# A change to a kernel

A Trainium2 kernel in Tile. Each change is traced through the code before it is run; then its result is given, and at the end why.

## The inputs

From the reference program:

~~~python
D_MODEL = 1024
BATCH = 1
SEQ = 256
DEPTH = 2
HEAD_DIM = 64
ROPE_DIM = HEAD_DIM // 4
ROPE_THETA = 500000.0
NORM_EPS = 1e-6
NEG_INF = -1e30
FORCE_SCORE = 1e6
MOBA_HEADS = D_MODEL // (2 * HEAD_DIM)
MOBA_BLOCK = 256
MOBA_TOPK = 3
MOBA_QCHUNK = 32
DIFF_HEADS = D_MODEL // (4 * HEAD_DIM)
DIFF_VDIM = 2 * HEAD_DIM
DIFF_QCHUNK = 128
MOBA_W = MOBA_HEADS * HEAD_DIM
DIFF_QK_W = DIFF_HEADS * 2 * HEAD_DIM
DIFF_V_W = DIFF_HEADS * DIFF_VDIM
EVEN_IN = 3 * MOBA_W + 2 * DIFF_QK_W + DIFF_V_W
EVEN_MIX = MOBA_W + DIFF_V_W
NSA_HEADS = D_MODEL // HEAD_DIM
NSA_GROUP = 4
NSA_KV_HEADS = NSA_HEADS // NSA_GROUP
CMP_BLOCK = 32
CMP_STRIDE = 16
CMP_HIDDEN = 256
SLC_BLOCK = 64
SLC_TOPN = 16
WINDOW = 512
NSA_QCHUNK = 16
NSA_Q_W = NSA_HEADS * HEAD_DIM
NSA_KV_W = NSA_KV_HEADS * HEAD_DIM
ODD_IN = NSA_Q_W + 6 * NSA_KV_W + 3 * NSA_HEADS
ODD_MIX = NSA_Q_W
MOE_GROUPS = 4
MOE_PER_GROUP = 4
MOE_EXPERTS = MOE_GROUPS * MOE_PER_GROUP
MOE_TOPK = 2
MOE_FF = 256
DEPTH_2 = 1
def setup_inputs(seed=0):
    out = dict(first_inputs(seed))
    for name, value in second_inputs(seed + 1).items():
        if name != "x":
            out[name + "_2"] = value
    return out
def setup_inputs(seed=0):
    import zlib
    import numpy as np
    out = dict(_drawn_inputs(seed))
    spreads = {}
    factors = {'norm1_g': 8.0,
     'norm2_g': 3.541,
     'ev_lambda': 8.0,
     'ev_subln_g': 6.379,
     'od_cmp_pos': 5.244,
     'od_cmp_b1': 8.0,
     'od_cmp_b2': 27.39,
     'moe_bg': 6.619,
     'moe_be': 8.0,
     'b_mod_2': 3.979,
     'conv_b_2': 5.006,
     'd_skip_2': 5.72,
     'ssd_norm_w_2': 6.205,
     'forget_b_2': 25.776,
     'b_router_group_2': 18.442,
     'b_router_expert_2': 56.318,
     'ln2_b_2': 2.822}
    for name, (base, spread) in spreads.items():
        noise = np.random.default_rng([zlib.crc32(name.encode()), seed]).standard_normal(out[name].shape)
        drawn = base * np.exp(spread * noise) if base else spread * noise
        out[name] = jnp.asarray(drawn.astype(out[name].dtype))
    for name, factor in factors.items():
        out[name] = (out[name] * factor).astype(out[name].dtype)
    return out
~~~

## The kernel

This version passes the check below. Parts that the changes do not touch are left out, as marked.

~~~python
import math
from contextlib import ExitStack, contextmanager
import concourse.bass as bass
import concourse.tile as tile
from concourse import mybir
from concourse.masks import make_identity
from concourse._compat import with_exitstack
F32 = mybir.dt.float32
F32R = mybir.dt.float32r
BF16 = mybir.dt.bfloat16
I32 = mybir.dt.int32
AF = mybir.ActivationFunctionType
OP = mybir.AluOpType
AX = mybir.AxisListType
ET = mybir.EngineType
P = 128
D = 1024
NT = 2
KB = D // P
HD = 64
NE = 16
CAP = 64
NEG = -1e30
NORM_EPS = 1e-6
LN_EPS = 1e-5
ALPHA = 2.0 ** 0.25
LAMBDA_INIT = 0.8 - 0.6
MORE_MAX = NT * P * 2 // (CAP + 1)
EXTRA_AT = 8
MIX_CAP = (10, 22, 34)
MOE_AT = (14, 27, 36)
LATER_AT = 12
GN = 4
ADA_PE = range(36)
NRING = 9
NLATE = 4
LATE_END = 4
GELU_C = math.sqrt(2.0 / math.pi)
@with_exitstack
def transformer_kernel(ctx: ExitStack, tc: tile.TileContext, A, out, stages=None):
    nc = tc.nc
    PE, ACT, DVE, POOL = nc.tensor, nc.scalar, nc.vector, nc.gpsimd
    def on(s):
        return stages is None or s in stages
    cp = ctx.enter_context(tc.tile_pool(name="cp", bufs=1))
    ring = ctx.enter_context(tc.tile_pool(name="ring", bufs=NRING))
    keep = ctx.enter_context(tc.tile_pool(name="keep", bufs=1))
    ps = ctx.enter_context(tc.tile_pool(name="ps", bufs=1, space=bass.MemoryType.PSUM))
    class Phase:
        pool = None
        def tile(self, *a, **k):
            return self.pool.tile(*a, **k)
    wk = Phase()
    @contextmanager
    def phase(name):
        with tc.tile_pool(name=name, bufs=1) as p:
            wk.pool = p
            yield
            wk.pool = None
    def f32(ap):
        return ap.bitcast(F32)
    def mm(o, l, r, start, stop):
        return PE.matmul(o, l, r, start=start, stop=stop, skip_group_check=True)
    def psA(name="pa"):
        return ps.tile([P, 512], F32, tag="pa", name=name, bufs=4)
    def psB(name="pb"):
        return ps.tile([P, 512], F32, tag="pb", name=name, bufs=4)
    def big(shape, dt=F32, name="big"):
        return keep.tile(shape, dt, tag="b8", name=name, bufs=5)
    def mid(shape, dt=F32, name="mid"):
        return wk.tile(shape, dt, tag="b4", name=name, bufs=NMID[0])
    def sml(shape, dt=F32, name="sml"):
        return keep.tile(shape, dt, tag="s", name=name, bufs=6)
    def row(name="row"):
        return keep.tile([P, 512], F32, tag="row", name=name, bufs=3)
    def tiny(shape, dt=F32, name="tiny"):
        return keep.tile(shape, dt, tag="tiny", name=name, bufs=20)
    NMID, NPR = [4], [3]
    late = [0]
    def rtile(name):
        if late[0]:
            late[0] += 1
            if (late[0] - 2) % (NRING + NLATE) >= NRING:
                return wk.tile([P, 2048], F32, tag="w2", name=name, bufs=NLATE)
        return ring.tile([P, 2048], F32, tag="w", name=name)
    def wtile(src, a, b, name="w"):
        step = 2048 // b
        out = []
        for a0 in range(0, a, step):
            n = min(step, a - a0)
            v = rtile(name)[:, :n * b].rearrange("p (a b) -> p a b", b=b)
            nc.sync.dma_start(v, src[:, a0:a0 + n])
            out += [v[:, j] for j in range(n)]
        return out
    ident = cp.tile([P, P], F32, name="ident")
    make_identity(nc, ident)
    identb = cp.tile([P, P], BF16, name="identb")
# ... lines 98 to 100 left out
    maskq = cp.tile([P, P], BF16, name="maskq")
    DVE.tensor_scalar(maskq, diff, 0.0, NEG, op0=OP.is_gt, op1=OP.mult)
    maskt = cp.tile([P, P], BF16, name="maskt")
    DVE.tensor_scalar(maskt, diff, 0.0, NEG, op0=OP.is_lt, op1=OP.mult)
    uinc = cp.tile([P, P], F32, name="uinc")
    DVE.tensor_scalar(uinc, diff, 0.0, None, op0=OP.is_ge)
    ustr = cp.tile([P, P], BF16, name="ustr")
    DVE.tensor_scalar(ustr, diff, 0.0, None, op0=OP.is_gt)
    ones = cp.tile([P, P], F32, name="ones")
    DVE.memset(ones, 1.0)
    mhalf = cp.tile([P, 1], F32, name="mhalf")
    DVE.memset(mhalf, -0.5)
    onesb = cp.tile([P, P], BF16, name="onesb")
    DVE.memset(onesb, 1.0)
    iota_c = cp.tile([P, CAP], F32, name="iota_c")
    POOL.iota(iota_c, pattern=[[1, CAP]], base=0, channel_multiplier=0, allow_small_or_imprecise_dtypes=True)
    iota_e = cp.tile([P, NE], F32, name="iota_e")
    POOL.iota(iota_e, pattern=[[1, NE]], base=0, channel_multiplier=0, allow_small_or_imprecise_dtypes=True)
    more = NT * P // CAP - 1
    iota_x = cp.tile([P, NE, more], F32, name="iota_x")
    POOL.iota(iota_x, pattern=[[-more, NE], [-1, more]], base=NE * more, channel_multiplier=0,
              allow_small_or_imprecise_dtypes=True)
    thr = cp.tile([P, NE, more], F32, name="thr")
    POOL.iota(thr, pattern=[[0, NE], [CAP, more]], base=CAP, channel_multiplier=0,
              allow_small_or_imprecise_dtypes=True)
    rank4 = cp.tile([P, 4], F32, name="rank4")
    POOL.iota(rank4, pattern=[[-1, 4]], base=4, channel_multiplier=0, allow_small_or_imprecise_dtypes=True)
    x = cp.tile([P, NT, D], F32, name="x")
    cT = {}
    def load_c(key, q):
        r = tiny([P, KB], name="craw" + key)
        q.dma_start(r, A[key].rearrange("o (p kb) -> p (o kb)", kb=KB))
        th = tiny([P, KB], name="cth" + key)
        ACT.activation(th, r, AF.Tanh, scale=0.5)
        DVE.scalar_tensor_tensor(th, th, 1.0, r, op0=OP.add, op1=OP.mult)
        t = cp.tile([P, KB, 32], F32, name="ct" + key)
        POOL.memset(t, 0.0)
        DVE.tensor_scalar(t[:, :, 0], th, 0.5, None, op0=OP.mult)
        cT[key] = t
    load_c("c", nc.sync)
    bcol = cp.tile([P, 3, 6, KB], F32, name="bcol")
    gcol = cp.tile([P, 2, 2, KB], F32, name="gcol")
    brow = cp.tile([48, P], F32, name="brow")
    def load_bias(l):
        b = A["ada_b"][l] if l < 2 else A["b_mod_2"][0]
        nc.scalar.dma_start(bcol[:, l], b.rearrange("(v p kb) -> p v kb", v=6, kb=KB))
        for a in range(2):
            nc.scalar.dma_start(brow[16 * l + 8 * a:16 * l + 8 * a + 8],
                                b[(3 * a + 2) * D:(3 * a + 3) * D].rearrange("(j d) -> j d", d=P))
    load_bias(0)
    for i in range(2):
        nc.scalar.dma_start(gcol[:, i], A[("norm1_g", "norm2_g")[i]].rearrange("l (p kb) -> p l kb", kb=KB))
    for t in range(NT):
        nc.scalar.dma_start(x[:, t], A["x"][0, t * P:(t + 1) * P])
    rope = cp.tile([P, NT, 2, 16], F32, name="rope")
    prm = cp.tile([P, P], F32, name="prm")
    convw = cp.tile([P, 80], F32, name="convw")
    wr = cp.tile([P, 3, KB, 20], F32, name="wr")
    br = cp.tile([P, 3, 20], F32, name="br")
    prm_r = sml([P, P], name="prm_r")
    DVE.memset(prm_r, 0.0)
    def load_rest():
        nc.scalar.dma_start(rope, A["rope"].rearrange("(t p) a b -> p t a b", p=P))
        load_c("c_2", nc.scalar)
        load_bias(1)
        load_bias(2)
        nc.scalar.dma_start(prm_r[0:64], A["conv_w_2"][0].rearrange("j (cb p) -> (j cb) p", p=P))
        nc.scalar.dma_start(prm_r[64:80], A["conv_b_2"][0].rearrange("(cb p) -> cb p", p=P))
        nc.scalar.dma_start(prm_r[80:88], A["ssd_norm_w_2"][0].rearrange("(cb p) -> cb p", p=P))
        nc.scalar.dma_start(prm_r[88:120], A["od_cmp_pos"][0].rearrange("k (j h) d -> (k j) (h d)", h=2))
        nc.scalar.dma_start(prm_r[120:121], A["ev_subln_g"])
        nc.scalar.dma_start(prm_r[121:122, 0:64], A["od_cmp_b2"][0, 0:1])
        nc.scalar.dma_start(prm_r[121:122, 64:128], A["od_cmp_b2"][0, 0:1])
        for l in range(3):
            for c0, c1, w, b in ((0, 4, "moe_wg", "moe_bg"), (4, 20, "moe_we", "moe_be")) if l < 2 else \
                    ((0, 4, "w_router_group_2", "b_router_group_2"), (4, 20, "w_router_expert_2", "b_router_expert_2")):
                i = l if l < 2 else 0
                nc.scalar.dma_start(wr[:, l, :, c0:c1], A[w][i].rearrange("(p kb) n -> p kb n", kb=KB))
                nc.scalar.dma_start(br[:, l, c0:c1], A[b][i].partition_broadcast(P))
        pp = psB("pprm")
        PE.transpose(pp[:, :P], prm_r, ident)
        DVE.tensor_copy(prm, pp[:, :P])
        DVE.tensor_scalar(convw, prm[:, 0:80], 0.5, None, op0=OP.mult)
    tasks = []
    def ada_w(l):
        return A["ada_w"][l] if l < 2 else A["w_mod_2"][0]
    def gemv(l, v, hf):
        c0 = v * D + hf * 512
        wt = wtile(ada_w(l)[:, c0:c0 + 512].rearrange("(p kb) n -> p kb n", kb=KB), KB, 512, name="wada")
        acc = row("acc")
        c = cT["c" if l < 2 else "c_2"]
        if done[0] in ADA_PE:
            p = psB("pgemv")
            for k in range(2):
                for j in range(4):
                    mm(p[32 * j:32 * j + 32], c[:, 2 * j + k], wt[2 * j + k], k == 0, k == 1)
            ACT.activation(acc, p, AF.Copy)
        else:
            DVE.tensor_scalar(acc, wt[0], c[:, 0, 0:1], None, op0=OP.mult)
            for kb in range(1, KB):
                DVE.scalar_tensor_tensor(acc, wt[kb], c[:, kb, 0:1], acc, op0=OP.mult, op1=OP.add)
        return acc
    def mod_cols(l, v, name, finish):
        t = cp.tile([P, KB], F32, name="mc" + name)
        def half(hf):
            acc = gemv(l, v, hf).rearrange("q (p kb) -> q kb p", kb=KB)
            p = psB("pmod")
            s = slice(64 * hf, 64 * hf + 64)
            for kb in range(KB):
                mm(p[s, kb:kb + 1], acc[:, kb], ones[:, 0:1], True, True)
            finish(t[s], p[s, :KB], s)
        for hf in range(2):
            tasks.append(lambda hf=hf: half(hf))
        return t
    def mod_shift(l, v, name):
        return mod_cols(l, v, name, lambda o, p, s: DVE.tensor_add(o, p, bcol[s, l, v]))
    def mod_scale(l, v, i, name):
        def finish(o, p, s):
            DVE.scalar_tensor_tensor(o, p, 1.0, bcol[s, l, v], op0=OP.add, op1=OP.add)
            if l < 2:
                DVE.tensor_mul(o, o, gcol[s, i, l])
        return mod_cols(l, v, name, finish)
    def mod_gate(l, v, name, plus):
        out_ = {}
        def half(hf):
            if hf == 0:
                out_["g"] = keep.tile([P, D], F32, tag="gate", name="gate" + name, bufs=2)
            acc = gemv(l, v, hf)
            p = psB("pgate")
            s = slice(hf * 512, (hf + 1) * 512)
            r = 16 * l + 8 * ((v - 2) // 3) + 4 * hf
            mm(p, ones, acc, True, False)
            for j in range(4):
                mm(p[:, j * P:(j + 1) * P], ident[0:48, r + j:r + j + 1].to_broadcast([48, P]), brow, False, j == 3)
            ACT.activation(out_["g"][:, s], p, AF.Copy, bias=plus)
        for hf in range(2):
# ... lines 237 to 240 left out
    def fill(n=1):
        while n > 0 and tasks and done[0] < cap[0]:
            tasks.pop(0)()
            done[0] += 1
            n -= 1
    def fill_to(n):
        cap[0] = max(cap[0], n)
        fill(n - done[0])
    def pow_rstd(o, i, scale, eps):
        DVE.tensor_scalar(o, i, scale, eps, op0=OP.mult, op1=OP.add)
        POOL.tensor_tensor(o, o, mhalf[:, 0:1].to_broadcast(o.shape) if len(o.shape) == 2 else mhalf[:, 0:1, None].to_broadcast(o.shape),
                           op=OP.pow)
    def rms_stats(src):
        ss = tiny([P, NT, 2], name="ss")
        for hf in range(2):
            for t in range(NT):
                ACT.activation(row("junk"), src[:, t, hf * 512:(hf + 1) * 512], AF.Square,
                               accum_out=ss[:, t, hf:hf + 1])
        r = tiny([P, NT], name="rstd")
        DVE.tensor_add(r, ss[:, :, 0], ss[:, :, 1])
        pow_rstd(r, r, 1.0 / D, NORM_EPS)
        return r, None
# ... lines 263 to 275 left out
    def stats(src, kind):
        return (rms_stats if kind == "rms" else ln_stats)(src)
# ... lines 278 to 292 left out
    def split_to(hi, lo, src, eng=None):
        ACT.activation(hi, src, AF.Copy)
        DVE.tensor_sub(lo, src, f32(hi))
    def transposed(xn, k2, ps_):
        p = ps_("ptr")
        for j in range(2):
            for t in range(NT):
                PE.transpose(p[:, j * 256 + t * P: j * 256 + (t + 1) * P], xn[:, t, 2 * k2 + j], ident)
        return p
# ... lines 302 to 320 left out
    def split_w(wv, n, name="ws"):
        hi = keep.tile([P, 512], F32R, tag="whi", name=name + "h", bufs=3)[:, :n]
        lo = keep.tile([P, 512], F32R, tag="wlo", name=name + "l", bufs=3)[:, :n]
        ACT.activation(hi, wv, AF.Copy)
        DVE.tensor_sub(lo, wv, f32(hi))
        return hi, lo
    def projA(h, src, n, kbs, k0=0):
        hi, lo = h
        wt = wtile(src[:, k0:], kbs - k0, n)
        if k0:
            wt = wtile(src[:, :k0], k0, n) + wt
        pt = [psA(f"pA{t}") for t in range(NT)]
        order = [(k0 + i) % kbs for i in range(kbs)]
        for kb in order:
            wh, wl = split_w(wt[kb], n)
            for t in range(NT):
                ts_ = slice(t * P, (t + 1) * P)
                mm(pt[t][:, :n], hi[:, kb, ts_], wh, kb == order[0], False)
                mm(pt[t][:, :n], hi[:, kb, ts_], wl, False, False)
                mm(pt[t][:, :n], lo[:, kb, ts_], wh, False, kb == order[-1])
        return pt
    def projB(h, src, n, small=False):
        hi, lo = h
        if small:
            wv = wk.tile([P, KB, 48], F32, tag="wsm", name="wsm", bufs=1)[:, :, :n]
            for c0, s in src:
                nc.sync.dma_start(wv[:, :, c0:c0 + s.shape[2]], s)
            wt = [wv[:, kb] for kb in range(KB)]
        else:
            wt = wtile(src, KB, n)
        nb = (n + P - 1) // P
        pt = [psA(f"pB{m}")[:, :256] for m in range(nb)]
        for kb in range(KB):
            wh, wl = split_w(wt[kb], n)
            for m in range(nb):
                c = slice(m * P, min(n, (m + 1) * P))
                mo = pt[m][0:c.stop - c.start]
                mm(mo, wh[:, c], hi[:, kb], kb == 0, False)
                mm(mo, wh[:, c], lo[:, kb], False, False)
                mm(mo, wl[:, c], hi[:, kb], False, kb == KB - 1)
        return [pt[m][0:min(P, n - m * P)] for m in range(nb)]
    def w_cols(w, c0, n):
        return w[:, c0:c0 + n].rearrange("(p kb) n -> p kb n", kb=KB)
    def w_nat(w, c0, n):
        return w[:, c0:c0 + n].rearrange("(kb p) n -> p kb n", p=P)
    def out_proj(oT, w, kbs, evac, k0=0):
        for hf in range(2):
            pt = projA(oT, w_nat(w, hf * 512, 512), 512, kbs, k0)
            for t in range(NT):
                evac(t, hf, pt[t])
    def resid(gate_, alpha):
        def f(t, hf, p):
            gate = gate_()
            s = slice(hf * 512, (hf + 1) * 512)
            tmp = row("rtmp")
            DVE.tensor_mul(tmp, p, gate[:, s])
            if alpha == 1.0:
                (POOL if t == 0 else DVE).tensor_add(x[:, t, s], x[:, t, s], tmp)
            else:
                DVE.scalar_tensor_tensor(x[:, t, s], x[:, t, s], alpha, tmp, op0=OP.mult, op1=OP.add)
        def all_(t, hf, p):
            if t is not None:
                return f(t, hf, p)
            for hf in range(2):
                for t in range(NT):
                    f(t, hf, p[t][hf])
        return all_
    def apply_rope(v, t, nh):
        T = v[:, :nh, 0:16]
        a = wk.tile([P, 16, 16], F32, tag="ropa", name="ropa", bufs=1)[:, :nh]
        b = wk.tile([P, 16, 16], F32, tag="ropb", name="ropb", bufs=1)[:, :nh]
        cos = rope[:, t, 0][:, None, :].to_broadcast([P, nh, 16])
        nsin = rope[:, t, 1, 0:8][:, None, :].to_broadcast([P, nh, 8])
        psin = rope[:, t, 1, 8:16][:, None, :].to_broadcast([P, nh, 8])
        POOL.tensor_mul(a, T, cos)
        POOL.tensor_mul(b[:, :, 0:8], T[:, :, 8:16], nsin)
        POOL.tensor_mul(b[:, :, 8:16], T[:, :, 0:8], psin)
        POOL.tensor_add(T, a, b)
    def evac_qk(pt, dst, nh, scale, rope_n):
        for t in range(NT):
            ACT.activation(dst[:, t], pt[t][:, :nh * HD].rearrange("p (h d) -> p h d", d=HD), AF.Copy, scale=scale)
            if rope_n:
                apply_rope(dst[:, t], t, rope_n)
    def evac_v(pt, dst, n):
        for t in range(NT):
            DVE.tensor_copy(dst[:, t], pt[t][:, :n])
    def pair_T(src, npair, name, dst=None):
        if dst is None:
            dst = mid([P, npair, NT * P], name=name)
        for i in range(0, npair, 2):
            p = psB("pqk")
            m = min(2, npair - i)
            for j in range(m):
                for t in range(NT):
                    PE.transpose(p[:, j * 256 + t * P: j * 256 + (t + 1) * P],
                                 src[:, t, 2 * (i + j):2 * (i + j) + 2].rearrange("p h d -> p (h d)"), ident)
            if (i // 2) % 2 == 0:
                ACT.activation(dst[:, i:i + m], p[:, :m * 256].rearrange("p (a b) -> p a b", b=256), AF.Copy)
            else:
                DVE.tensor_copy(dst[:, i:i + m], p[:, :m * 256].rearrange("p (a b) -> p a b", b=256))
        return dst
    def softmax_pair(qa, ka, normalise=True):
        pr = wk.tile([P, 2, 384], F32, tag="pr", name="pr", bufs=NPR[0])
# ... lines 424 to 439 left out
    def scale_p(pr, h, s0, s1):
        DVE.tensor_scalar(pr[:, h, 0:P], pr[:, h, 0:P], s0, None, op0=OP.mult)
        DVE.tensor_scalar(pr[:, h, P:384], pr[:, h, P:384], s1, None, op0=OP.mult)
    evn = [0]
    def prob_T(prh):
        p = psB("ppt")
        for j in range(3):
            PE.transpose(p[:, j * P:(j + 1) * P], prh[:, j * P:(j + 1) * P], ident)
        d = wk.tile([P, 384], F32, tag="prT", name="prT", bufs=4)
        evn[0] += 1
        if evn[0] % 2:
            ACT.activation(d, p[:, :384], AF.Copy)
        else:
            DVE.tensor_copy(d, p[:, :384])
        return d
    def pv(o, v, prT, start=True, stop=True):
        mm(o[:, 0:256], v(0), prT[:, 0:256], start, False)
        mm(o[:, P:256], v(1), prT[:, 256:384], False, stop)
    def pipelined(n, start, finish, ahead):
        got = {}
        for i in range(n + ahead):
            if i < n:
                got[i] = start(i)
            if i >= ahead:
                finish(i - ahead, got.pop(i - ahead))
    def attn_heads(npair, qa, ka, v, oh, ol, i0, after=None, ahead=1):
        def start(i):
            return softmax_pair([qa(2 * i), qa(2 * i + 1)], [ka(2 * i), ka(2 * i + 1)])
        def finish(i, got):
            pr, ri = got
            if after:
                after(i)
            po = psB("po")
            for h in range(2):
                scale_p(pr, h, ri[:, 0, h:h + 1], ri[:, 1, h:h + 1])
                prT = prob_T(pr[:, h])
                pv(po[h * HD:(h + 1) * HD], lambda t, hh=2 * i + h: v(t, hh), prT)
            split_to(oh[:, i0 + i], ol[:, i0 + i], po[:, :256])
        pipelined(npair, start, finish, ahead)
    def moe(l, kind, sc, sh, W, ff, gate, alpha, need, later=None):
        fb = ff // P
        wsc = wk.tile([P, KB, 20], F32, tag="wsc", name="wsc", bufs=1)
        DVE.tensor_mul(wsc, wr[:, l], sc[:, :, None].to_broadcast([P, KB, 20]))
        p = psB("pcst")
        for kb in range(KB):
            mm(p[:, 0:20], sh[:, kb:kb + 1].to_broadcast([P, P]), wr[:, l, kb], kb == 0, kb == KB - 1)
        if kind == "ln":
            for kb in range(KB):
                mm(p[:, 32:52], ones, wsc[:, kb], kb == 0, kb == KB - 1)
        cst = wk.tile([P, 2, 20], F32, tag="cst", name="cst", bufs=1)
        DVE.tensor_add(cst[:, 0], p[:, 0:20], br[:, l])
        if kind == "ln":
            DVE.tensor_copy(cst[:, 1], p[:, 32:52])
# ... lines 493 to 502 left out
        for kb in range(KB):
# ... lines 504 to 520 left out
        def first_of(v, m, oh):
            c = tiny([P, NT, 4], name="fo")
            DVE.tensor_tensor(c, v, m[:, :, None].to_broadcast([P, NT, 4]), op=OP.is_ge)
            DVE.tensor_mul(c, c, rank4[:, None, :].to_broadcast([P, NT, 4]))
            cm = tiny([P, NT], name="fom")
            DVE.tensor_reduce(cm, c, axis=AX.X, op=OP.max)
            DVE.tensor_tensor(oh, c, cm[:, :, None].to_broadcast([P, NT, 4]), op=OP.is_equal)
        gl = lg[:, :, 0:4]
        gm = tiny([P, NT], name="gm")
        DVE.tensor_reduce(gm, gl, axis=AX.X, op=OP.max)
# ... lines 531 to 538 left out
        DVE.tensor_reduce(m1, elg, axis=AX.X, op=OP.max)
# ... lines 540 to 542 left out
        DVE.scalar_tensor_tensor(el2, oh1, NEG, elg, op0=OP.mult, op1=OP.add)
        m2 = tiny([P, NT], name="m2")
        DVE.tensor_reduce(m2, el2, axis=AX.X, op=OP.max)
# ... lines 546 to 562 left out
        G = big([P, NT, NE * CAP], F32R, name="G")
        def slots(e0, n):
            for t in range(NT):
                DVE.tensor_tensor(G[:, t, e0 * CAP:(e0 + n) * CAP].rearrange("p (e c) -> p e c", c=CAP),
                                  iota_c[:, None, :].to_broadcast([P, n, CAP]),
                                  posm[:, t, e0:e0 + n, None].to_broadcast([P, n, CAP]), op=OP.is_equal)
        slots(0, GN)
        over = wk.tile([P, NE, more], F32, tag="over", name="over", bufs=1)
# ... lines 571 to 580 left out
        DVE.tensor_reduce(gw, ge, axis=AX.X, op=OP.add)
# ... lines 582 to 613 left out
        def slot_w(g, e, o, p):
            for t in range(NT):
                mm(p[0:CAP, o:o + 1], f32(g(t)), combf[:, t, e:e + 1], t == 0, t == NT - 1)
        def weights(e):
            def of(n, k):
                v = W[n][e]
                if len(v.shape) == 3:
                    v = v.rearrange("o a b -> (o a) b")
                return v.rearrange("(p k) n -> p k n", k=k)
            return [(of(n, k), k, c) for n, k, c in (("gate", KB, ff), ("up", KB, ff), ("down", fb, D))]
        def loaded(e):
            return [wtile(*a, "we") for a in weights(e)]
        def loaded_late(e):
            def one(src, k, c):
                n, have = 1024 // c, {}
                def get(i):
                    if i // n not in have:
                        v = wk.tile([P, 2048], F32, tag="w2", name="wx", bufs=NLATE)[:, :n * c]
                        v = v.rearrange("p (a b) -> p a b", b=c)
                        nc.scalar.dma_start(v, src[:, i // n * n:i // n * n + n])
                        have[i // n] = v
                    return have[i // n][:, i % n]
                return get
            return [one(*a) for a in weights(e)]
        def up_part(w, xg):
            ph = psB("ph")
            for kb in range(KB):
                mm(ph[0:64, :ff], xg(kb), w[0](kb), kb == 0, kb == KB - 1)
                mm(ph[64:128, :ff], xg(kb), w[1](kb), kb == 0, kb == KB - 1)
            return ph
        def act_part(ph, csi):
            gp, up = ph[0:64, :ff], ph[64:128, :ff]
            th = row("th")[0:CAP, :ff]
            ACT.activation(th, gp, AF.Tanh, scale=0.5)
            DVE.scalar_tensor_tensor(th, th, 1.0, gp, op0=OP.add, op1=OP.mult)
            a = wk.tile([CAP, 512], F32, tag="act", name="act", bufs=1)[:, :ff]
            DVE.scalar_tensor_tensor(a, th, csi, up, op0=OP.mult, op1=OP.mult)
            return a
        def slots_T(g):
            p = psB("pS")
            for t in range(NT):
                PE.transpose(p[0:CAP, t * P:(t + 1) * P], f32(g(t)), ident)
            S = wk.tile([P, NT * P], F32R, tag="S", name="S", bufs=3)
            ACT.activation(S[0:CAP], p[0:CAP, :256], AF.Copy)
            DVE.tensor_copy(S[CAP:P], f32(S[0:CAP]))
            return S
        def act_T(a):
            pT = psB("paT")
            av = a.rearrange("q (p f) -> q f p", f=fb)
            for f in range(fb):
                PE.transpose(pT[:, f * CAP:(f + 1) * CAP], av[:, f], ident[:CAP, :CAP])
            aT = wk.tile([P, 4 * CAP], F32, tag="aT", name="aT", bufs=2)[:, :fb * CAP]
            ACT.activation(aT, pT[:, :fb * CAP], AF.Copy)
            return aT
        def down_part(w, aT):
            py = psB("py")
            for f in range(fb):
                for hf in range(2):
                    mm(py[64 * hf:64 * hf + 64], aT[:, f * CAP:(f + 1) * CAP], w[2](f)[:, hf * 512:(hf + 1) * 512],
                       f == 0, f == fb - 1)
            y = [keep.tile([P, 512], F32R, tag=("whi", "wlo")[hf], name=f"y{hf}", bufs=3) for hf in range(2)]
            for hf in range(2):
                s, o = slice(64 * hf, 64 * hf + 64), slice(64 - 64 * hf, 128 - 64 * hf)
                ACT.activation(y[hf][s], py[s], AF.Copy)
                DVE.tensor_sub(y[hf][o], py[s], f32(y[hf][s]))
            return y
        def scatter(S, y, first, last):
            for t in range(NT):
                for hf in range(2):
                    mm(yacc[t][hf], S[:, t * P:(t + 1) * P], y[hf], first, last)
        def extra():
            top = tiny([P, 1], name="xtop")
            DVE.tensor_reduce(top, over.rearrange("p e b -> p (e b)"), axis=AX.X, op=OP.max)
            this = wk.tile([P, NE, more], F32, tag="xthis", name="xthis", bufs=1)
# ... lines 688 to 691 left out
            def pick(o, v):
                tmp = tiny([P, NE], name="xpick")
                DVE.tensor_mul(tmp, v, eoh)
                DVE.tensor_reduce(o, tmp, axis=AX.X, op=OP.add)
# ... lines 696 to 705 left out
            Gb = wk.tile([P, NT, CAP], F32R, tag="Gb", name="Gb", bufs=1)
# ... lines 707 to 723 left out
            for t in range(NT):
                mm(p[0:CAP, 0:1], f32(Gb[:, t]), cc[:, t:t + 1], t == 0, t == NT - 1)
            cb = tiny([CAP, 1], name="csb")
            DVE.tensor_scalar(cb, p[0:CAP, 0:1], 0.5, None, op0=OP.mult)
            S = slots_T(lambda t: Gb[:, t])
            a = act_part(up_part(w, lambda kb: xb[:, kb]), cb)
            scatter(S, down_part(w, act_T(a)), False, False)
        cs = tiny([CAP, NE], name="cs")
        def slot_ws(e0, n):
            p = psB("pcs")
            for e in range(e0, e0 + n):
                slot_w(lambda t: G[:, t, e * CAP:(e + 1) * CAP], e, e, p)
            DVE.tensor_scalar(cs[:, e0:e0 + n], p[0:CAP, e0:e0 + n], 0.5, None, op0=OP.mult)
# ... lines 737 to 742 left out
        for e in range(NE + 2):
# ... lines 744 to 753 left out
            if e < NE:
                S = slots_T(lambda t: G[:, t, e * CAP:(e + 1) * CAP])
# ... lines 756 to 767 left out
                late[0] = 0
            if e == LATER_AT and later:
                later()
            if e == EXTRA_AT:
                n = nc.values_load(nover_i[0:1, 0:1], engines=(ET.PE, ET.Activation, ET.DVE, ET.SP))
                for i in range(MORE_MAX):
                    with tc.If(n > i):
                        extra()
        fill_to(need)
        resid(gate, alpha)(None, None, yacc)
    def first_moe(l):
        moe(l, "rms", m[l]["sc2"], m[l]["sh2"],
            dict(gate=A["moe_w_gate"][l], up=A["moe_w_up"][l], down=A["moe_w_down"][l]), 256, m[l]["g2"], 1.0,
            12 * l + 12)
    def even_mixer(h, gate):
        w = A["ev_w_in"][0]
        lp = sml([P, 4, 64], name="lp")
        nc.sync.dma_start(lp, A["ev_lambda"].partition_broadcast(P).rearrange("p o a b -> p (o a) b"))
        lpr = sml([P, 2, 64], name="lpr")
        lpv = lp.rearrange("p (a b) d -> p a b d", b=2)
        DVE.tensor_mul(lpr, lpv[:, :, 0], lpv[:, :, 1])
        le = tiny([P, 2], name="le")
        DVE.tensor_reduce(le, lpr, axis=AX.X, op=OP.add)
        ACT.activation(le, le, AF.Exp)
        nlam = tiny([P, 1], name="nlam")
        DVE.tensor_sub(nlam, le[:, 1:2], le[:, 0:1])
        DVE.tensor_scalar(nlam, nlam, LAMBDA_INIT, None, op0=OP.subtract)
        def proj(c):
            return projA(h, w_cols(w, c * 512, 512), 512, KB)
        def hd(T):
            return lambda n: T[64 * (n % 2):64 * (n % 2) + 64, n // 2]
        oh = big([P, KB, NT * P], F32R, name="oTh")
        ol = big([P, KB, NT * P], F32R, name="oTl")
        qb = mid([P, NT, 8, HD], name="qb")
        pt = proj(3)
        load_rest()
        evac_qk(pt, qb, 8, 0.125, 8)
        fill()
        kb = mid([P, NT, 8, HD], name="kb")
        evac_qk(proj(4), kb, 8, 1.0, 8)
        fill()
        qT2 = pair_T(qb, 4, "qT2")
        kT2 = pair_T(kb, 4, "kT2")
        q2, k2 = hd(qT2), hd(kT2)
        vb = mid([P, NT, 512], name="vb")
        evac_v(proj(5), vb, 512)
        fill()
        ob = mid([P, NT, 4, P], name="ob")
        late = {}
        def between(i):
            if i == 0:
                late["qa"] = mid([P, NT, 8, HD], name="qa")
                evac_qk(proj(0), late["qa"], 8, 0.125, 8)
                fill()
            if i == 1:
                late["ka"] = mid([P, NT, 8, HD], name="ka")
                evac_qk(proj(1), late["ka"], 8, 1.0, 8)
                fill()
            if i == 2:
                late["qT"] = pair_T(late["qa"], 4, "qT")
                late["kT"] = pair_T(late["ka"], 4, "kT")
                late["va"] = mid([P, NT, 512], name="va")
                evac_v(proj(2), late["va"], 512)
                fill()
        def d_start(i):
            return softmax_pair([q2(2 * i), q2(2 * i + 1)], [k2(2 * i), k2(2 * i + 1)])
        def d_finish(i, got):
            pr, ri = got
            between(i)
            rl = tiny([P, 2], name="rl")
            DVE.tensor_scalar(rl, ri[:, :, 1], nlam, None, op0=OP.mult)
            scale_p(pr, 1, rl[:, 0:1], rl[:, 1:2])
            DVE.scalar_tensor_tensor(pr[:, 0, 0:P], pr[:, 0, 0:P], ri[:, 0, 0:1], pr[:, 1, 0:P],
                                     op0=OP.mult, op1=OP.add)
# ... lines 842 to 873 left out
    def odd_mixer(h, gate):
        w = A["od_w_in"][0]
        pg = projB(h, [(0, w_cols(w, 2560, 48))], 48, small=True)[0]
        gT = wk.tile([48, 256], F32, tag="gT", name="gT", bufs=1)
        ACT.activation(gT, pg, AF.Tanh, scale=0.5)
        gt = wk.tile([P, NT, 48], F32, tag="gtk", name="gtk", bufs=1)
# ... lines 880 to 883 left out
        gv = gt.rearrange("p t (h c) -> p t h c", c=3)
        def proj(c):
            return projA(h, w_cols(w, c * 512, 512), 512, KB)
        def dup_T(src, nh, evac):
            for i in range(0, nh, 2):
                p = psB("pdup")
                for j in range(2):
                    for t in range(NT):
                        PE.transpose(p[0:HD, j * 256 + t * P:j * 256 + (t + 1) * P], src[:, t, i + j], ident)
                evac(i, p[0:HD].rearrange("p (a b) -> p a b", b=256))
        kcv = mid([P, NT, 8, HD], name="kcv")
        evac_qk(proj(2), kcv, 8, 1.0, 4)
        fill()
        kc2 = big([P, 8, 256], name="kc2")
        def evac_c(i, p):
            ACT.activation(kc2[0:64, i:i + 2, 0:256], p, AF.Copy)
            DVE.tensor_copy(kc2[64:128, i:i + 2, 0:255], kc2[0:64, i:i + 2, 1:256])
# ... lines 901 to 915 left out
        for s in range(2):
            nc.sync.dma_start(b1[64 * s:64 * s + 64], A["od_cmp_b1"][0, s].partition_broadcast(64))
        hx = sml([P, 256], name="hx")
        hu = sml([P, 256], name="hu")
# ... lines 920 to 924 left out
        DVE.tensor_scalar(hu, hu, 0.044715, 1.0, op0=OP.mult, op1=OP.add)
        DVE.tensor_mul(hu, hu, hx)
        ACT.activation(hu, hu, AF.Tanh, scale=GELU_C)
        DVE.scalar_tensor_tensor(hu, hu, 1.0, hx, op0=OP.add, op1=OP.mult)
# ... lines 929 to 933 left out
        w2 = wk.tile([P, 2, 2, HD], F32, tag="cw2", name="cw2", bufs=1)
        nc.sync.dma_start(w2, A["od_cmp_w2"][0].rearrange("s (f p) e -> p s f e", p=P))
        w2d = wk.tile([P, 2, 2, HD], F32, tag="cw2d", name="cw2d", bufs=1)
        DVE.tensor_copy(w2d, w2[:, 0, :, None, :].to_broadcast([P, 2, 2, HD]))
# ... lines 938 to 940 left out
        kcT = wk.tile([P, 60], F32, tag="kcT", name="kcT", bufs=1)
        DVE.tensor_scalar(kcT, p[:, 0:60], prm[:, 121:122], None, op0=OP.add)
        b2v = wk.tile([16, HD], F32, tag="b2v", name="b2v", bufs=1)
        nc.sync.dma_start(b2v, A["od_cmp_b2"][0, 1].partition_broadcast(16))
        vc = wk.tile([P, 4, HD], F32, tag="vc", name="vc", bufs=1)
        for r in range(4):
# ... lines 947 to 952 left out
        b2b = wk.tile([P, HD], F32, tag="b2b", name="b2b", bufs=1)
        nc.sync.dma_start(b2b, A["od_cmp_b2"][0, 1].partition_broadcast(P))
        for r in range(4):
            s = slice(32 * r, 32 * r + 15)
            DVE.tensor_add(vc[s], vc[s], b2b[s, None, :].to_broadcast([15, 4, HD]))
        qT = big([P, 8, 256], name="qnT")
        for c in range(2):
            q = mid([P, NT, 8, HD], name="qn")
            evac_qk(proj(c), q, 8, 0.125, 8)
            fill()
            pair_T(q, 4, "qnT", qT[:, 4 * c:4 * c + 4])
        kwT = big([P, 4, 2, 256], name="kwT")
        vw = big([P, 2, NT, 256], name="vw")
        for s in range(2):
            kv = mid([P, NT, 8, HD], name="kvw")
            evac_qk(proj(3 + s), kv, 8, 1.0, 4)
            fill()
            def evac_k(i, p, s=s):
                ACT.activation(kwT[0:64, i:i + 2, s], p, AF.Copy)
                DVE.tensor_copy(kwT[64:128, i:i + 2, s], kwT[0:64, i:i + 2, s])
            dup_T(kv, 4, evac_k)
            POOL.tensor_copy(vw[:, s], kv[:, :, 4:8].rearrange("p t h d -> p t (h d)"))
        cmask = wk.tile([P, NT, 15], F32, tag="cmask", name="cmask", bufs=1)
        POOL.iota(cmask, pattern=[[P, NT], [-16, 15]], base=-31, channel_multiplier=1,
                  allow_small_or_imprecise_dtypes=True)
        cval = wk.tile([P, NT], F32, tag="cval", name="cval", bufs=1)
        DVE.tensor_scalar(cval, cmask[:, :, 0], 0.0, None, op0=OP.is_ge)
        DVE.tensor_scalar(cmask, cmask, 0.0, NEG, op0=OP.is_lt, op1=OP.mult)
        pcT = mid([P, 4, NT * P], name="pcT")
        for t in range(NT):
# ... lines 983 to 989 left out
            e = wk.tile([P, 16, 32], F32, tag="ec", name="ec", bufs=1)
# ... lines 991 to 1010 left out
        def o_start(n):
# ... lines 1012 to 1024 left out
            pr = wk.tile([P, 2, 384], F32, tag="pr", name="pr", bufs=NPR[0])
# ... lines 1026 to 1052 left out
    OFF = [0]
    for s in (1024, 2048, 16, 512, 512, 512, 8, 1024, 1024):
        OFF.append(OFF[-1] + s)
    def hybrid_mixer(h, emit):
        w = A["w_in_2"][0]
        pd = projB(h, [(0, w_cols(w, OFF[2], 16)), (16, w_cols(w, OFF[6], 8))], 24, small=True)[0]
        bcol = wk.tile([24, 2], F32, tag="bcol", name="bcol", bufs=1)
        nc.sync.dma_start(bcol[0:16, 0:1], A["dt_bias_2"].rearrange("o h -> h o"))
        nc.sync.dma_start(bcol[16:24, 0:1], A["forget_b_2"].rearrange("o h -> h o"))
        POOL.iota(bcol[:, 1:2], pattern=[[0, 1]], base=0, channel_multiplier=1, allow_small_or_imprecise_dtypes=True)
        DVE.tensor_scalar(bcol[:, 1:2], bcol[:, 1:2], 16.0, None, op0=OP.is_lt)
        DVE.tensor_scalar(bcol[:, 1:2], bcol[:, 1:2], 2.0, -1.0, op0=OP.mult, op1=OP.add)
        def t24(nm):
            return sml([24, 256], name=nm)
# ... lines 1067 to 1070 left out
        DVE.tensor_scalar(u, e, 1.0, None, op0=OP.add)
# ... lines 1072 to 1076 left out
        DVE.scalar_tensor_tensor(z, v, 0.0, z, op0=OP.max, op1=OP.add)
# ... lines 1078 to 1080 left out
        dtn = wk.tile([P, NT, 24], F32, tag="dtn", name="dtn", bufs=1)
        DVE.tensor_copy(dtn, p[:, :48].rearrange("p (t n) -> p t n", t=NT))
        alog = wk.tile([P, 16], F32, tag="alog", name="alog", bufs=1)
        nc.sync.dma_start(alog, A["a_log_2"][0].partition_broadcast(P))
        ACT.activation(alog, alog, AF.Exp)
        a = wk.tile([P, NT, 16], F32, tag="adt", name="adt", bufs=1)
# ... lines 1087 to 1095 left out
        cum = wk.tile([P, 64], F32, tag="cum", name="cum", bufs=1)
        DVE.tensor_copy(cum, p[:, 0:64])
        nF = cum[:, 0:16].rearrange("p (t h) -> p t h", t=NT)
        toend = wk.tile([P, 3, 16], F32, tag="toend", name="toend", bufs=1)
# ... lines 1100 to 1105 left out
        def conv_block(cb, pt, dst):
            ub = wk.tile([P, 260], F32, tag="ub", name="ub", bufs=1)
            POOL.memset(ub[:, 0:3], 0.0)
            ACT.activation(ub[:, 3:259], pt, AF.Copy)
            v = sml([P, 256], name="cv")
            DVE.tensor_scalar(v, ub[:, 0:256], convw[:, cb:cb + 1], convw[:, 64 + cb:65 + cb], op0=OP.mult, op1=OP.add)
            for j in range(1, 4):
                DVE.scalar_tensor_tensor(v, ub[:, j:j + 256], convw[:, 16 * j + cb:16 * j + cb + 1], v,
                                         op0=OP.mult, op1=OP.add)
            th = sml([P, 256], name="cth")
            ACT.activation(th, v, AF.Tanh)
            DVE.scalar_tensor_tensor(dst, th, 1.0, v, op0=OP.add, op1=OP.mult)
        def conv_chunk(c):
            pts = projB(h, w_cols(w, OFF[1] + c * 512, 512), 512)
            for m, pt in enumerate(pts):
                cb = 4 * c + m
                dst = xsT[:, cb] if c < 2 else (bT if c == 2 else cTt)[:, m]
                conv_block(cb, pt, dst)
            fill()
        qk = []
        for c in range(2):
            au = mid([P, NT, 8, 66], name=f"aug{c}")
            pt = projA(h, w_cols(w, OFF[3 + c], 512), 512, KB)
            for t in range(NT):
                ACT.activation(au[:, t, :, 0:64], pt[t].rearrange("p (h d) -> p h d", d=HD), AF.Copy,
                               scale=0.125 if c == 0 else 1.0)
            if c == 0:
# ... lines 1133 to 1138 left out
            T = big([66, 8, 256], name=f"augT{c}")
# ... lines 1140 to 1170 left out
        dsk_r = wk.tile([P, 16], F32, tag="dskr", name="dskr", bufs=1)
        nc.sync.dma_start(dsk_r, A["d_skip_2"][0].partition_broadcast(P))
        dsk = wk.tile([P, 8], F32, tag="dsk", name="dsk", bufs=1)
        for j in range(2):
            DVE.tensor_copy(dsk[64 * j:64 * j + 64], dsk_r[64 * j:64 * j + 64, j:16:2])
        nw = wk.tile([P, 8], F32, tag="nw", name="nw", bufs=1)
        DVE.tensor_copy(nw, prm[:, 80:88])
        for b in range(8):
            py = psA("py_ssd")
            for hh in range(2):
# ... lines 1181 to 1187 left out
                dm = wk.tile([P, 384], F32, tag="prT", name="dm", bufs=4)
# ... lines 1189 to 1198 left out
        g2s = wk.tile([P, 256], F32, tag="g2s", name="g2s", bufs=1)
        for c in range(2):
            pts = projB(h, w_cols(w, OFF[0] + c * 512, 512), 512)
            fill()
            for m, pt in enumerate(pts):
                b = 4 * c + m
                th = sml([P, 256], name="zth")
                ACT.activation(th, pt, AF.Tanh, scale=0.5)
                DVE.scalar_tensor_tensor(th, th, 1.0, pt, op0=OP.add, op1=OP.mult)
                g = sml([P, 256], name="gb")
                DVE.scalar_tensor_tensor(g, xsT[:, b], 0.5, th, op0=OP.mult, op1=OP.mult)
# ... lines 1210 to 1223 left out
        DVE.tensor_scalar(rss, rss, 0.5, None, op0=OP.mult)
        mg = big([P, NT, D], name="merged")
        def gated_proj(oT, wo, kbs, off, evac):
            for hf in range(2):
                s = slice(hf * 512, (hf + 1) * 512)
                gt = mid([P, NT, 512], name="sig")
                pt = projA(h, w_cols(w, off + hf * 512, 512), 512, KB)
                for t in range(NT):
                    ACT.activation(gt[:, t], pt[t], AF.Tanh, scale=0.5)
                    POOL.tensor_scalar(gt[:, t], gt[:, t], 1.0, None, op0=OP.add)
                pt = projA(oT, w_nat(wo, hf * 512, 512), 512, kbs)
                for t in range(NT):
                    evac(t, s, pt[t], gt[:, t])
        def ev_att(t, s, p, gt):
            DVE.scalar_tensor_tensor(mg[:, t, s], p, 0.5, gt, op0=OP.mult, op1=OP.mult)
        def ev_ssd(t, s, p, gt):
            tmp = row("stmp")
            DVE.scalar_tensor_tensor(tmp, p, rss[:, t:t + 1], gt, op0=OP.mult, op1=OP.mult)
            DVE.tensor_add(mg[:, t, s], mg[:, t, s], tmp)
# ... lines 1243 to 1255 left out
    def rows(tiles, *vs):
        for t, v in zip(tiles, vs):
            nc.sync.dma_start(t, v.partition_broadcast(P))
        return tiles
    def deep_norm(gt, bt, out_=None):
        r, nb = ln_stats(x)
        for t in range(NT):
            for hf in range(2):
# ... lines 1264 to 1271 left out
                if out_ is not None:
                    nc.sync.dma_start(out_[0, t * P:(t + 1) * P, s], x[:, t, s])
    def ada(l):
        plus = 0.0 if l < 2 else 1.0
        return dict(sh1=mod_shift(l, 0, f"sh1{l}"), sc1=mod_scale(l, 1, 0, f"sc1{l}"),
                    g1=mod_gate(l, 2, f"g1{l}", plus), sh2=mod_shift(l, 3, f"sh2{l}"),
                    sc2=mod_scale(l, 4, 1, f"sc2{l}"), g2=mod_gate(l, 5, f"g2{l}", plus))
    m = [ada(l) for l in range(3)]
    for l in range(2):
        if l == 0 and not on("mix0"):
            load_rest()
        if l or not on("mix0"):
            fill_to(12 * l + 4)
# ... lines 1285 to 1296 left out
    if on("fin"):
        fg = big([P, D], name="fg")
        nc.sync.dma_start(fg, A["final_g"].partition_broadcast(P))
        r, _ = rms_stats(x)
        for t in range(NT):
# ... lines 1302 to 1313 left out
            def later():
                t = big([P, 2, D], name="lnp")
                ln.extend(rows([t[:, 0], t[:, 1]], A["ln2_g_2"][0], A["ln2_b_2"][0]))
# ... lines 1317 to 1320 left out
    else:
        fill_to(36)
        for t in range(NT):
            nc.sync.dma_start(out[0, t * P:(t + 1) * P], x[:, t])
_INS = ['x', 'c', 'norm1_g', 'norm2_g', 'final_g', 'ada_w', 'ada_b', 'ev_w_in', 'ev_w_out', 'ev_lambda',
        'ev_subln_g', 'od_w_in', 'od_w_out', 'od_cmp_pos', 'od_cmp_w1', 'od_cmp_b1', 'od_cmp_w2', 'od_cmp_b2',
        'moe_wg', 'moe_bg', 'moe_we', 'moe_be', 'moe_w_gate', 'moe_w_up', 'moe_w_down', 'c_2', 'w_mod_2',
        'b_mod_2', 'w_in_2', 'conv_w_2', 'conv_b_2', 'dt_bias_2', 'a_log_2', 'd_skip_2', 'ssd_norm_w_2',
        'forget_b_2', 'w_ssd_o_2', 'w_att_o_2', 'w_o_2', 'ln1_g_2', 'ln1_b_2', 'w_router_group_2',
        'b_router_group_2', 'w_router_expert_2', 'b_router_expert_2', 'w_gate_2', 'w_up_2', 'w_down_2',
        'ln2_g_2', 'ln2_b_2']
def rope_table():
    import numpy as np
    pos = np.arange(256, dtype=np.float32)
    inv = (np.float32(500000.0) ** (-np.arange(0, 16, 2, dtype=np.float32) / np.float32(16))).astype(np.float32)
    ang = pos[:, None] * inv[None, :]
    c, s = np.cos(ang), np.sin(ang)
    t = np.stack([np.concatenate([c, c], 1), np.concatenate([-s, s], 1)], 1)
    return np.ascontiguousarray(t.astype(np.float32))
def build(inputs, stages=None):
# ... lines 1341 to 1343 left out
    arrays, A = {}, {}
    for name in _INS + ["rope"]:
        a = rope_table() if name == "rope" else np.ascontiguousarray(inputs[name])
        arrays[f"in_{name}_dram"] = a
        A[name] = nc.dram_tensor(f"in_{name}_dram", a.shape, mybir.dt.from_np(a.dtype), kind="ExternalInput").ap()
    out = nc.dram_tensor("out_0_dram", (1, 256, 1024), F32, kind="ExternalOutput").ap()
# ... lines 1350 to 1352 left out
def kernel(**inputs):
    from concourse.bass_utils import run_bass_kernel_spmd
    nc, arrays = build(inputs)
    r = run_bass_kernel_spmd(nc, [arrays], core_ids=[0])
    return r.results[0]["out_0_dram"]
~~~

## The check

Each version is built for the chip and then run in the instruction-level simulator with its race detector on. The run must end, and the outputs must be finite and agree with the reference within bounds. A version can fail by a data race, a semaphore race, a deadlock, NaN or inf, wrong values, a read of memory that it has not written, or a refusal by the build. The simulator fills memory that was never written with NaN and refuses most reads of bytes that still belong to an earlier tile. Tile gives a tile its slot at its first write; tiles of one tag take their slots in the order in which the code first writes them, while other ready work may be reordered; a deadlock over slots is found when the kernel is built.

## Change 1, to the kernel above

~~~diff
--- before.py
+++ after.py
@@ -141,6 +141,7 @@
     bcol = cp.tile([P, 3, 6, KB], F32, name="bcol")
     gcol = cp.tile([P, 2, 2, KB], F32, name="gcol")
     brow = cp.tile([48, P], F32, name="brow")
+    DVE.memset(brow, 0.0)
     def load_bias(l):
         b = A["ada_b"][l] if l < 2 else A["b_mod_2"][0]
         nc.scalar.dma_start(bcol[:, l], b.rearrange("(v p kb) -> p v kb", v=6, kb=KB))
@@ -153,6 +154,7 @@
     for t in range(NT):
         nc.scalar.dma_start(x[:, t], A["x"][0, t * P:(t + 1) * P])
     rope = cp.tile([P, NT, 2, 16], F32, name="rope")
+    nc.scalar.dma_start(rope, A["rope"].rearrange("(t p) a b -> p t a b", p=P))
     prm = cp.tile([P, P], F32, name="prm")
     convw = cp.tile([P, 80], F32, name="convw")
     wr = cp.tile([P, 3, KB, 20], F32, name="wr")
@@ -160,23 +162,22 @@
     prm_r = sml([P, P], name="prm_r")
     DVE.memset(prm_r, 0.0)
     def load_rest():
-        nc.scalar.dma_start(rope, A["rope"].rearrange("(t p) a b -> p t a b", p=P))
-        load_c("c_2", nc.scalar)
+        load_c("c_2", nc.sync)
         load_bias(1)
         load_bias(2)
-        nc.scalar.dma_start(prm_r[0:64], A["conv_w_2"][0].rearrange("j (cb p) -> (j cb) p", p=P))
-        nc.scalar.dma_start(prm_r[64:80], A["conv_b_2"][0].rearrange("(cb p) -> cb p", p=P))
-        nc.scalar.dma_start(prm_r[80:88], A["ssd_norm_w_2"][0].rearrange("(cb p) -> cb p", p=P))
-        nc.scalar.dma_start(prm_r[88:120], A["od_cmp_pos"][0].rearrange("k (j h) d -> (k j) (h d)", h=2))
-        nc.scalar.dma_start(prm_r[120:121], A["ev_subln_g"])
-        nc.scalar.dma_start(prm_r[121:122, 0:64], A["od_cmp_b2"][0, 0:1])
-        nc.scalar.dma_start(prm_r[121:122, 64:128], A["od_cmp_b2"][0, 0:1])
+        nc.sync.dma_start(prm_r[0:64], A["conv_w_2"][0].rearrange("j (cb p) -> (j cb) p", p=P))
+        nc.sync.dma_start(prm_r[64:80], A["conv_b_2"][0].rearrange("(cb p) -> cb p", p=P))
+        nc.sync.dma_start(prm_r[80:88], A["ssd_norm_w_2"][0].rearrange("(cb p) -> cb p", p=P))
+        nc.sync.dma_start(prm_r[88:120], A["od_cmp_pos"][0].rearrange("k (j h) d -> (k j) (h d)", h=2))
+        nc.sync.dma_start(prm_r[120:121], A["ev_subln_g"])
+        nc.sync.dma_start(prm_r[121:122, 0:64], A["od_cmp_b2"][0, 0:1])
+        nc.sync.dma_start(prm_r[121:122, 64:128], A["od_cmp_b2"][0, 0:1])
         for l in range(3):
             for c0, c1, w, b in ((0, 4, "moe_wg", "moe_bg"), (4, 20, "moe_we", "moe_be")) if l < 2 else \
                     ((0, 4, "w_router_group_2", "b_router_group_2"), (4, 20, "w_router_expert_2", "b_router_expert_2")):
                 i = l if l < 2 else 0
-                nc.scalar.dma_start(wr[:, l, :, c0:c1], A[w][i].rearrange("(p kb) n -> p kb n", kb=KB))
-                nc.scalar.dma_start(br[:, l, c0:c1], A[b][i].partition_broadcast(P))
+                nc.sync.dma_start(wr[:, l, :, c0:c1], A[w][i].rearrange("(p kb) n -> p kb n", kb=KB))
+                nc.sync.dma_start(br[:, l, c0:c1], A[b][i].partition_broadcast(P))
         pp = psB("pprm")
         PE.transpose(pp[:, :P], prm_r, ident)
         DVE.tensor_copy(prm, pp[:, :P])
@@ -799,12 +800,12 @@
         oh = big([P, KB, NT * P], F32R, name="oTh")
         ol = big([P, KB, NT * P], F32R, name="oTl")
         qb = mid([P, NT, 8, HD], name="qb")
-        pt = proj(3)
-        load_rest()
-        evac_qk(pt, qb, 8, 0.125, 8)
+        evac_qk(proj(3), qb, 8, 0.125, 8)
         fill()
         kb = mid([P, NT, 8, HD], name="kb")
-        evac_qk(proj(4), kb, 8, 1.0, 8)
+        pt = proj(4)
+        load_rest()
+        evac_qk(pt, kb, 8, 1.0, 8)
         fill()
         qT2 = pair_T(qb, 4, "qT2")
         kT2 = pair_T(kb, 4, "kT2")
~~~

### Trace

1. The diff, in order.
   - Hunk 1: `DVE.memset(brow, 0.0)` on the `[48, P]` fp32 tile `brow`, pool `cp`, before `load_bias` is defined.
   - Hunk 2: the `rope` DMA is issued at top level on `nc.scalar`, right after `rope` is made.
   - Hunk 3: inside `load_rest` the `rope` DMA goes. `load_c("c_2", ...)` and the DMAs into `prm_r`, `wr`, `br` go from `nc.scalar` to `nc.sync`. `load_bias(1)` and `load_bias(2)` stay on `nc.scalar`.
   - Hunk 4: in `even_mixer`, `load_rest()` moves from between `proj(3)` and its `evac_qk` to between `proj(4)` and its `evac_qk`. Tags in play include `tiny`, `pa`, `pb`, `b4`, `w`.

2. Hunk 1, the writes to `brow`. The destination is `brow[16 * l + 8 * a:16 * l + 8 * a + 8]`. For l=0 this is rows 0-7 and 8-15; for l=1, 16-23 and 24-31; for l=2, 32-39 and 40-47. All 48 rows are covered, but only once all three calls have run. The memset covers partitions 0-47 from start partition 0, with 128 fp32 each: a legal SBUF write for VectorE. The DMAs of `load_bias(0)` overwrite rows 0-15 after it, a write after write on one tile, which Tile's dependency tracking orders. The memset precedes `load_bias(0)` in the code, so it cannot erase loaded biases.

3. Who reads `brow`, and when? `mod_gate` does `mm(p[:, j * P:(j + 1) * P], ident[0:48, r + j:r + j + 1].to_broadcast([48, P]), brow, False, j == 3)`. It contracts all 48 rows, selecting one by an identity column. A row of NaN would survive the multiplication by zero, so every row must be finite, including those of layers 1 and 2.

4. Does a gate task now run before `load_rest()`? Tasks of layer 0 come in the order sh1 (indices 0, 1), sc1 (2, 3), g1 (4, 5), sh2 (6, 7), sc2 (8, 9), g2 (10, 11). The `fill()` after the `evac_qk` of `proj(3)` now comes ahead of `load_rest()`. If four tasks have been done by then, it pops g1 half 0, with r = 0. Rows 0-3 are read through the selecting columns, and rows 16-47 hold the memset's zeros. The sum is bias row j plus 47 products with zero, all finite. For half 1, r = 4 and rows 4-7 come from `load_bias(0)`. The zero fill is what makes this early read safe.

5. After that read, `load_bias(1)` writes rows 16-31 and `load_bias(2)` rows 32-47 of the same tile. This is a write after read against the PE matmuls. The DMA follows the matmul in program order and both go through Tile, so a wait is generated. A DMA on the ACT queue then waits for PE. Could that close a cycle? The gate matmul needs `acc`, whose evacuation `ACT.activation(acc, p, AF.Copy)` is earlier work on ACT than the DMA, so the wait points backwards only.

6. Could a task before `load_rest()` need anything else it loads? `gemv` takes `cT["c" if l < 2 else "c_2"]`; for l=0 the key is "c", set by the top-level `load_c`. `mod_shift` and `mod_scale` read `bcol[s, l, v]` and `gcol[s, i, l]`; layer 0 of `bcol` and both `gcol` loads are at top level. One call of `fill()` runs one task. `MIX_CAP[0]` is 10, below the 12 tasks of layer 0, though the lines that apply it (within 1285-1296) are left out. A Python KeyError for "c_2" would need task 24 or later, and no printed path reaches that before `proj(4)`.

7. Hunk 2. `evac_qk(proj(3), qb, 8, 0.125, 8)` has `rope_n` = 8, so `apply_rope` reads `rope[:, t, 0]` and `rope[:, t, 1, ...]` before `load_rest()`. Had the DMA stayed in `load_rest`, those would be reads of unwritten bytes. The new top-level line writes all of `[P, 2, 2, 16]` from `A["rope"]`, 256 rows as (t p), the same pattern as the removed line. `rope` is allocated one line above it. Closed by `nc.scalar.dma_start(rope, ...)`.

8. Hunk 3, legality on SP. The transfers are plain fp32 copies, none casting, accumulating or transposing; the Trainium skill puts simple loads on SP or ACT alike, over the same DMA engines. The `wr` loads have 128 x 8 runs of 4 or 16 elements, 1024 descriptors, so 64 per engine if 128 partitions spread over 16: far from 65,535. `partition_broadcast` sources already go through SP for `lp`. The `prm_r` pieces are rows 0-64, 64-80, 80-88, 88-120, 120 and 121 in two halves, all disjoint. Rows 122-127 stay zero from `DVE.memset(prm_r, 0.0)`.

9. Do the completions of the mixed queues still gate the transpose? `PE.transpose(pp[:, :P], prm_r, ident)` reads every row written by DMAs on SP. Completion is not FIFO per issuing engine, but Tile tracks each access to `prm_r` and produces the waits, so the transpose is behind every DMA and the memset. `prm` and `convw` are then written from it.

10. First readers of `prm`, `convw`, `wr`, `br`. `convw` is read in `hybrid_mixer`, `wr` and `br` in `moe`, and `prm[:, 121:122]` in `odd_mixer`. A read of the subln row may sit in the left-out lines of `d_finish` and `even_mixer` (842-873), which come after the `proj(4)` line in program order. Between `proj(3)` and the new place there are only `evac_qk`, `fill()`, a `mid` allocation and `proj(4)`, none of which names them.

11. Slots and a deadlock question. While `load_rest()` runs, `pt` of `proj(4)` holds two of four `pa` slots; the two of `proj(3)` have their last readers in the earlier `evac_qk`. `pprm` takes one of four `pb`; the `pb` tiles of the earlier task are released by its own readers. `load_c("c_2", ...)` takes two `tiny` slots of 20; `le` and `nlam` are the printed ones ahead in the mixer, with hidden statistics besides. The number taken is unchanged, only two tiles later. `prm_r` occupies one `s` slot as before; no `sml` call lies between the old and new places.

12. Does SP stall behind itself? `craw` on SP is now behind the `w` loads of `proj(4)`, each of which waits for a ring slot freed by readers of earlier tiles. The eight `split_w` of `proj(4)` precede the tanh of `load_c` in the code, whose order is SP loads, ACT/DVE splits, then SP `craw`, then ACT tanh. Every edge runs forward, and the following `evac_qk(pt, kb, ...)` needs nothing further from SP. No cycle appears.

13. The order in `even_mixer` itself: `pt = proj(4)` is evacuated by `evac_qk(pt, kb, 8, 1.0, 8)` with the same scale and head count as before, and `qb` still receives `proj(3)` with 0.125. Values do not change. No tile is added, so no space sum is needed.

14. Weighing. The riskiest new access is the early gate matmul over all 48 rows of `brow` before layers 1 and 2 are loaded; `DVE.memset(brow, 0.0)` closes it. The second, the early rope read, is closed by the hoisted DMA. Left-out lines in `even_mixer`, `normed` and lines 1285-1296 leave a small remainder. The forecast is that the check passes.

Verdict before the run: it passes the check (chance of passing: 92 in 100).

### Result

The version passed the check.

## Why change 1 passed

A near version read memory that it had not written, or went out of bounds:

~~~text
RuntimeError: Attempt to read data for sbuf tensor brow_111 (id: 27) accessed memory that's partially uninitialized
~~~

From that version to this one:

~~~diff
--- before.py
+++ after.py
@@ -142,4 +142,5 @@
     gcol = cp.tile([P, 2, 2, KB], F32, name="gcol")
     brow = cp.tile([48, P], F32, name="brow")
+    DVE.memset(brow, 0.0)
     def load_bias(l):
         b = A["ada_b"][l] if l < 2 else A["b_mod_2"][0]
~~~

The weakest place is the gate task that now runs before `load_rest()`. The `fill()` after `evac_qk(proj(3), qb, 8, 0.125, 8)` can reach the first gate of layer 0, whose matmul takes `ident[0:48, r + j:r + j + 1].to_broadcast([48, P])` against the whole of `brow`. One row is selected, but all 48 are operands. At that point only `load_bias(0)` has written, rows 0-15; rows 16-47 wait for `load_bias(1)` and `load_bias(2)`, which the change places after `proj(4)`. In the earlier kernel `load_rest()` stood before that first `fill()`, so all rows had a writer.

`DVE.memset(brow, 0.0)` gives rows 16-47 finite zeros, and the unselected rows add nothing. It stands ahead of `load_bias(0)`, so no loaded bias is erased.

The near version differs by that one line, and its message names `brow_111` as "partially uninitialized": 16 of 48 rows written fits. The message names no instruction; the gate matmul is the likely reader, since it is the only printed read of `brow`. The rule comes from the check's statement and the message: every byte that an operand of a plain matmul like this one covers must have been written, whatever it is multiplied by.

On a chip. No chip run of this version is shown, and a pass in the simulator leaves that open.

The trace in hindsight. The forecast was right. Steps 3 and 4 decided it: all 48 rows are contracted, and the zeros make the early read safe. Step 4's "If four tasks have been done by then" rested on left-out lines; the near version's message supports it, since `brow` was read while partly unwritten.

False: step 11, "only two tiles later". The printed lines between the old and new places of `load_rest()` make no `tiny` tile, and across all tags they make more than two (`kb`, the two `pa` tiles of `proj(4)`, its weight tiles, its splits). The two-slot count for `load_c` is right, and the pass settles the deadlock doubt of steps 11 and 12 for the build and the simulator. The likely early reader stays unnamed by any message.

To carry over. When a loader that fills a tile piece by piece is moved later, check each matmul that takes the whole tile and selects a row through an identity column: the unselected rows also need a writer before it.
